# A change to a kernel

A Trainium2 kernel in raw Bass. Each change is traced through the code before it is run; then its result is given, and at the end why.

## The inputs

From the reference program:

~~~python
D_MODEL = 2048
BATCH = 1
SEQ = 256
DEPTH = 1
CTX_LEN = 256
GRID_W = 64
HEAD_DIM = 128
DA_HEADS = 8
DA_HALF = HEAD_DIM // 2
MLA_HEADS = 8
MLA_NOPE = 128
MLA_ROPE = 64
MLA_V = 128
Q_RANK = 384
KV_RANK = 256
ROPE_DIM = 64
ROPE_BASE = 10000.0
D_FF = 5632
CONV_W = 3
N_MOD = 6
EPS = 1e-6
Q_BLOCK = 128
DA_WIDTH = DA_HEADS * HEAD_DIM
MLA_WIDTH = MLA_HEADS * MLA_V
MIX_WIDTH = DA_WIDTH + MLA_WIDTH
MLA_QK = MLA_NOPE + MLA_ROPE
IN_WIDTH = 3 * DA_WIDTH + Q_RANK + KV_RANK + MLA_ROPE
DA_SCALE = 1.0 / math.sqrt(DA_HALF)
MLA_SCALE = 1.0 / math.sqrt(MLA_QK)
DEPTH_2 = 2
DN_QK_HEADS = 8
DN_V_HEADS = 16
DN_DK = 128
DN_DV = 128
DN_CONV = 4
DN_CHUNK = 64
SW_HEADS = 8
SW_PATTERNS = ((128, 1), (512, 4), (2048, 16))
SW_GROUPS = 3
SW_BLOCK = 128
ROPE_THETA = 500000.0
ROPE_DIM_2 = HEAD_DIM // 4
SC_WIDTH = 3072
SC_CONV = 3
A_Q = DN_QK_HEADS * DN_DK
A_K = DN_QK_HEADS * DN_DK
A_V = DN_V_HEADS * DN_DV
A_Z = A_V
B_Q = SW_GROUPS * SW_HEADS * HEAD_DIM
B_Z = B_V
def setup_inputs(seed=0):
    out = dict(first_inputs(seed))
    for name, value in second_inputs(seed + 1).items():
        if name != "x":
            out[name + "_2"] = value
    return out
def setup_inputs(seed=0):
    import zlib
    import numpy as np
    out = dict(_drawn_inputs(seed))
    spreads = {}
    factors = {'norm1_w': 4.827,
     'q_norm_w': 8.0,
     'kv_norm_w': 8.0,
     'lambda_q1': 4.41,
     'lambda_q2': 64.0,
     'lambda_k2': 3.883,
     'subln_w': 3.724,
     'conv_b': 8.0,
     'norm2_w': 4.902}
    for name, (base, spread) in spreads.items():
        noise = np.random.default_rng([zlib.crc32(name.encode()), seed]).standard_normal(out[name].shape)
        drawn = base * np.exp(spread * noise) if base else spread * noise
        out[name] = __import__('jax').numpy.asarray(drawn.astype(out[name].dtype))
    for name, factor in factors.items():
        out[name] = (out[name] * factor).astype(out[name].dtype)
    return out
~~~

## The kernel

This version passes the check below. Parts that the changes do not touch are left out, as marked.

~~~python
import math
from contextlib import ExitStack
import numpy as np
import concourse.bass as bass
from concourse import mybir
F32 = mybir.dt.float32
F32R = mybir.dt.float32r
ALU = mybir.AluOpType
ACT = mybir.ActivationFunctionType
AX = mybir.AxisListType.X
P = 128
SEQ = 256
TILES = SEQ // P
D = 2048
KT = D // P
CHUNK = 512
# ... lines 17 to 21 left out
HD = 128
# ... lines 23 to 32 left out
DA_SCALE = 1.0 / math.sqrt(HALF)
MLA_SCALE = 1.0 / math.sqrt(NOPE + ROPE)
LAMBDA_INIT = 0.8 - 0.6 * math.exp(-0.3 * 0)
N_MOD = 6
DN_QK, DN_V, DN_D = 8, 16, 128
DN_CHUNK = 64
SW_GROUPS, SW_HEADS = 3, 8
# ... lines 40 to 44 left out
W_BQ = SW_GROUPS * SW_HEADS * HD
W_RAW = DN_V * DN_D + W_BQ + 3 * SW_HEADS * HD
SW_SCALE = HD ** -0.5
# ... lines 48 to 69 left out
        self.engine, self.sem, self.n, self.loop_at = engine, sem, 0, None
# ... lines 71 to 73 left out
        i, first, per_turn, start = self.loop_at
# ... lines 75 to 77 left out
    def done(self, instruction):
        self.n += 1
        instruction.then_inc(self.sem, 1)
        if self.loop_at is None:
            self.engine.wait_ge(self.sem, self.n)
        else:
            i, first, per_turn, _ = self.loop_at
            self.engine.wait_ge(self.sem, (i - first) * per_turn + self.n)
class Layer:
    def __init__(self, w, chunks, groups, pieces, accs, k0=0, both=False):
        self.w, self.chunks, self.groups, self.k0, self.both = w, chunks, groups, k0, both
# ... lines 89 to 94 left out
def build_program(nc, A, out):
    with ExitStack() as ctx:
        sems = {}
        def sem(name):
            if name not in sems:
                sems[name] = ctx.enter_context(nc.semaphore(name))
            return sems[name]
# ... lines 102 to 129 left out
        X = place("X", [P, TILES, D])
# ... lines 131 to 134 left out
        ident = place("ident_sb", [P, P])
# ... lines 136 to 144 left out
        ps = ctx.enter_context(nc.psum_tensor("ps", [P, 8, CHUNK], F32))
        pos = 0
        C = {}
# ... lines 148 to 194 left out
        def load_piece(sp, L, p, kt, n_k, c_at, ncols=CHUNK, i=None, step=0):
# ... lines 196 to 202 left out
        def load_chunk(sp, L, n, c_at, ncols=CHUNK, i=None, step=0, skip=0):
# ... lines 204 to 206 left out
        def split_hi(act, L, n, g, ncols=CHUNK, i=None, step=0):
# ... lines 208 to 211 left out
            nc.scalar.activation(w_hi[s][:, 0:n_k, 0:ncols], raw[s][:, 0:n_k, 0:ncols], ACT.Copy
                                 ).then_inc(sem("hi_done"), 1)
        def split_lo(dve, L, n, g, ncols=CHUNK, i=None, step=0):
# ... lines 215 to 220 left out
        def split_chunk(split, eng, L, n, ncols=CHUNK, i=None, step=0, hooks={}, skip=0):
# ... lines 222 to 233 left out
        def matmul_chunk(pe, L, n, c, acts, ncols=CHUNK, i=None, step=0, cstep=0, hooks={}, by_tile=False):
# ... lines 235 to 279 left out
        def chunk_done(eng, L, n, i=None, step=0):
            eng.wait_ge(sem("piece_used"), at(L.p0 + (n + 1) * L.per, i, step))
        def tile_of(buf, first=0):
# ... lines 283 to 316 left out
        def ada_sp(sp):
# ... lines 318 to 320 left out
            sp.dma_start(ident[:], A["const_ident"]).then_inc(sem("cols_in"), 16)
# ... lines 322 to 360 left out
        def ada_out(dve, chain, M):
            part, c = divmod(ADA_ORDER[M], ADA_COLS)
# ... lines 363 to 367 left out
            if part == 1:
                nc.vector.tensor_tensor(scol[:], both, pair(C["b_s1"]), ALU.add).then_inc(sem("cols_out"), 1)
                dve.wait_ge(sem("cols_out"), M + 1)
                chain.done(nc.vector.scalar_tensor_tensor(m1[:, kt, :], scol[:], 1.0, pair(C["norm1_w"]), ALU.add, ALU.mult))
            else:
                nc.vector.tensor_tensor(sh1[:, kt, :], both, pair(C["b_sh1"]), ALU.add).then_inc(sem("cols_out"), 1)
                dve.wait_ge(sem("cols_out"), M + 1)
        def z_place(j):
            quarter, r = divmod(j, 4)
# ... lines 377 to 380 left out
        def z_flip(pe, j):
# ... lines 382 to 386 left out
            for k in range(2):
                c = slice((kt + k) * P, (kt + k + 1) * P)
                for t in range(TILES):
                    src, right = (ctx_in[t][:, c], diag_c[:, t, :]) if of_ctx else (X[:, t, c], diag[:, t, :])
                    last = nc.tensor.matmul(ps[:, 7, (k * TILES + t) * P:(k * TILES + t + 1) * P], src, right,
                                            start=True, stop=True)
            last.then_inc(sem("flip_t"), 1)
        def z_copy(act, j):
            act.wait_ge(sem("flip_t"), j + 1)
            nc.scalar.activation(z_tile(j).rearrange("p k s -> p (k s)"), ps[:, 7, :], ACT.Copy).then_inc(sem("z_done"), 1)
# ... lines 397 to 399 left out
        def h_form(dve, j):
# ... lines 401 to 404 left out
            for k in range(2):
                last = nc.vector.tensor_scalar(tmp_f(j)[:, k, :], z_tile(j)[:, k, :], m1[:, kt + k, int(of_ctx):int(of_ctx) + 1],
                                               sh1[:, kt + k, int(of_ctx):int(of_ctx) + 1], ALU.mult, ALU.add)
# ... lines 408 to 412 left out
        def h_high(act, j):
            act.wait_ge(sem("flip_f"), j + 1)
            nc.scalar.activation(h_split(j)[0], tmp_f(j), ACT.Copy).then_inc(sem("flip_hi"), 1)
# ... lines 416 to 507 left out
        FLIPS = {"h": KT, "lat": 7, "mix": KT // 2, "n2": KT // 2, "n3": KT // 2,
                 "mix2": MIX_KT // 2, "n4": KT // 2}
        FLIP_BANKS = {"mix": 4, "n3": 4, "mix2": 2, "n4": 4}
# ... lines 511 to 524 left out
        def square_part(act, name, src, n, t, k, group=0, junk=None):
# ... lines 526 to 531 left out
        def x_squares(act, name, L, n, tiles=range(TILES)):
# ... lines 533 to 539 left out
        def sum_parts(dve, name, s_at, squares, group=0):
            dve.wait_ge(sem("norm_ss"), squares_until(name, squares))
            nc.vector.reduce_sum(stat[:, s_at:s_at + TILES], part[:, 8 * group:8 * group + 8].rearrange("p (t n) -> p t n", t=TILES),
                                 AX).then_inc(sem("x_part"), 1)
        def root_act(act, name, k, s_at, n=TILES):
            act.wait_ge(sem("x_part"), x_part_until("n3" if name == "fn" else name, k))
            nc.scalar.activation(stat[:, s_at:s_at + n], stat[:, s_at:s_at + n], ACT.Sqrt, bias=C["eps2" if name == "n3" else "eps"],
                                 scale=1.0 / D).then_inc(sem("norm_rms"), 1)
        def root_table(act, i):
            nc.scalar.activation(stat[:, 28 + i:29 + i], C["eps"], ACT.Sqrt)
        def norm_stats_act(act, name, srcs, n_ch, s_at):
# ... lines 551 to 554 left out
            nc.scalar.activation(stat[:, s_at:s_at + len(srcs)], stat[:, s_at:s_at + len(srcs)], ACT.Sqrt,
                                 bias=C["eps"], scale=1.0 / n_ch).then_inc(sem("norm_rms"), 1)
        sq = place("sq_scratch", [P, D], at=S0)
        def sq_scratch(n):
            return sq[:, 0:n]
        def norm_diag_dve(dve, name, n, s_at, chain, diag=diag):
            wait_rms(dve, name)
            chain.done(nc.vector.reciprocal(stat[:, s_at:s_at + n], stat[:, s_at:s_at + n]))
            for t in range(n):
                last = nc.vector.tensor_scalar(diag[:, t, :], ident[:], stat[:, s_at + t:s_at + t + 1], None, ALU.mult)
# ... lines 565 to 578 stand in the diff
            for j in range(n_pairs):
                flip_pair(pe, name, src, right, j)
        def flip_hooks(pe, L, name, src, right, first_wait, ready=None, first=0):
            n_pairs = FLIPS[name]
            flipped = [first]
            def until(n):
                while flipped[0] < min(n, n_pairs):
                    if ready:
                        ready(pe, flipped[0])
                    flip_pair(pe, name, src, right, flipped[0])
# ... lines 589 to 598 left out
        def flip_dve(dve, name, n_pairs, scale, shift, hi, lo, hooks={}):
# ... lines 600 to 604 left out
            for j in range(n_pairs):
# ... lines 606 to 610 left out
                for k in range(2):
# ... lines 612 to 614 left out
                    if shift is None:
                        last = nc.vector.tensor_scalar(f, src, scale(kt), None, ALU.mult)
                    else:
                        last = nc.vector.tensor_scalar(f, src, scale(kt), shift(kt), ALU.mult, ALU.add)
# ... lines 619 to 624 left out
        def flip_hi(act, name, pairs, scale, hi):
            for j in pairs:
                act.wait_ge(sem("flip_t"), flips_before(name) + j + 1)
                for k in [slice(0, 2)] if name in ("mix", "mix2") else [slice(0, 1), slice(1, 2)]:
                    last = nc.scalar.activation(hi[:, 2 * j + k.start:2 * j + k.stop, :], flipped_pair(name, j)[:, k, :], ACT.Copy,
                                                scale=scale(2 * j + k.start))
                last.then_inc(sem("flip_hi"), 1)
        def flip_lo(dve, name, pairs, scale, hi, lo):
            for j in pairs:
                dve.wait_ge(sem("flip_hi"), flips_before(name) + j + 1)
                for k in [slice(0, 2)] if name in ("mix", "mix2") else [slice(0, 1), slice(1, 2)]:
                    kt = slice(2 * j + k.start, 2 * j + k.stop)
                    last = nc.vector.scalar_tensor_tensor(lo[:, kt, :], flipped_pair(name, j)[:, k, :], scale(kt.start),
                                                          hi[:, kt, :].bitcast(F32), ALU.mult, ALU.subtract)
                last.then_inc(sem("flip_lo"), 1)
        def flip_act(act, name, n_pairs, hi):
            for j in range(n_pairs):
                act.wait_ge(sem("flip_f"), copies_before(name) + j + 1)
                nc.scalar.activation(hi[:, 2 * j:2 * j + 2, :], tmp_f(j), ACT.Copy).then_inc(sem("flip_hi"), 1)
# ... lines 644 to 647 left out
        def c_of(name, first=0):
# ... lines 649 to 691 left out
        def late_load(sp, n):
# ... lines 693 to 696 left out
            M, r = divmod(n, UNITS)
# ... lines 698 to 722 left out
        def proj_hi(act, p):
# ... lines 724 to 732 left out
            nc.scalar.activation(w_hi[s][:, 0:n_k, 0:ncols], raw[p % RAW_PROJ][:, 0:n_k, 0:ncols], ACT.Copy
# ... lines 734 to 748 left out
        def store_act(act, j):
# ... lines 750 to 762 left out
            nc.scalar.activation(stg[0][:, :, 0:w], ps[:, proj_pair(c):proj_pair(c) + 2, 0:w], ACT.Copy
# ... lines 764 to 787 left out
        def lat_stats(act, is_q):
# ... lines 789 to 794 left out
            nc.scalar.activation(cols, cols, ACT.Sqrt, bias=C["eps"], scale=1.0 / n).then_inc(sem("lat_rms"), 1)
# ... lines 796 to 807 left out
        def lat_flip(pe, ms):
# ... lines 809 to 811 left out
            for k, m in enumerate(ms):
                for t in range(TILES):
                    last = nc.tensor.transpose(ps[:, 7, (k * TILES + t) * P:(k * TILES + t + 1) * P], lat_source(m, t)[0], ident[:])
# ... lines 815 to 829 left out
        def lat_high(act, ms):
            for m in ms:
                act.wait_ge(sem("flip_f"), LAT0 + m + 1)
                nc.scalar.activation(lat_hi[m][:], lat_f[m % 2][:], ACT.Copy).then_inc(sem("flip_hi"), 1)
# ... lines 834 to 846 left out
        def late_unit(dve, chain, n):
            M, r = divmod(n, UNITS)
# ... lines 849 to 851 left out
            for k in range(2):
# ... lines 853 to 855 left out
                elif k == 0:
                    chain.done(nc.vector.scalar_tensor_tensor(acc, w, cs, acc, ALU.mult, ALU.add))
                else:
                    nc.vector.scalar_tensor_tensor(acc, w, cs, acc, ALU.mult, ALU.add).then_inc(sem("late_used"), 1)
            dve.wait_ge(sem("late_used"), n + 1)
        def late_total(pe, M):
            pe.wait_ge(sem("late_used"), UNITS * (M + 1))
            part, c = divmod(LATE_ORDER[M], ADA_COLS)
# ... lines 864 to 871 left out
        def late_out(dve, chain, M):
            part, c = divmod(LATE_ORDER[M], ADA_COLS)
# ... lines 874 to 881 left out
            nc.vector.tensor_tensor(C[name][:, kt], ps[:, 6, 0:2 * CT:2], C["b_" + name][:, kt], ALU.add
                                    ).then_inc(sem("cols_out"), 1)
            if part == 4 and c == ADA_COLS - 1:
                dve.wait_ge(sem("cols_out"), N_ADA + M + 1)
                chain.done(nc.vector.scalar_tensor_tensor(C["m2"], C["s2"], 1.0, C["norm2_w"], ALU.add, ALU.mult))
        def gate_out(dve, which, bank):
            dve.wait_ge(sem("gate_b_in"), 16 * (which + 1))
            nc.vector.tensor_tensor(gate_rows[which][0:CT, :], ps[0:CT, bank, :], gate_bias[which][0:CT, :],
                                    ALU.add).then_inc(sem("gate_row"), 1)
# ... lines 891 to 912 left out
        def tile_list(tiles, first, k0=0):
# ... lines 914 to 990 left out
        def att_load_qk(eng, h, i=None):
# ... lines 992 to 1003 left out
            for d, s_ in zip(dsts, srcs):
                eng.dma_start(d, tok(s_)).then_inc(sem(f"at_qk_in{par}"), 16)
# ... lines 1006 to 1033 left out
        def g2_add(dve, kt, c):
# ... lines 1035 to 1042 left out
            else:
                last = nc.vector.scalar_tensor_tensor(acc, w, cs, acc, ALU.mult, ALU.add)
# ... lines 1045 to 1092 left out
        def rotate(chain, name, parts, i=None):
            for b, (x, c, s_) in enumerate(parts):
# ... lines 1095 to 1101 left out
                for h in range(2):
                    for t in range(x.shape[1]):
                        last = nc.gpsimd.tensor_tensor(m1[:, t, :, h, :], halves(x)[:, t, :, 1 - h, :],
                                                       halves(s_)[:, t, :, h, :], ALU.mult)
            chain.done(last)
            for b, (x, c, s_) in enumerate(parts):
# ... lines 1108 to 1111 left out
        def att_rope(pool, chain, h, i=None):
# ... lines 1113 to 1164 left out
        def bank(h, t):
# ... lines 1166 to 1200 left out
        def over_heads(eng, emit, chain=None, per=0):
# ... lines 1202 to 1241 left out
        def att_kT(act, h, i=None):
# ... lines 1243 to 1245 left out
            nc.scalar.activation(kT[par][:], ps[:, 5, :], ACT.Copy).then_inc(sem("at_kT"), 1)
        def att_exp(act, u, i=None):
# ... lines 1248 to 1252 left out
            for j in range(1 if latent else 2):
                last = nc.scalar.activation(ex[par][:, j, :], ps[:, bank(u // 2, par) if latent else 2 * par + j, :], ACT.Exp,
                                            bias=mx[par][:, 2 + j:3 + j], scale=MLA_SCALE if latent else DA_SCALE,
# ... lines 1256 to 1283 left out
        def sub_rms(act):
            act.wait_ge(sem("at_dve"), 3)
            nc.scalar.activation(ssum[:], ssum[:], ACT.Sqrt, bias=C["eps"], scale=1.0 / HD).then_inc(sem("act_once"), 1)
        def att_max(dve, chain, u, i=None):
# ... lines 1288 to 1295 left out
        def att_weights(dve, chain, u, i=None):
# ... lines 1297 to 1324 left out
        def lambda_dve(dve, chain):
            dve.wait_ge(sem("lam_in"), 16 * 4)
            chain.done(nc.vector.tensor_tensor(lam_in[:, 0:4:2, :], lam_in[:, 0:4:2, :], lam_in[:, 1:4:2, :], ALU.mult))
            nc.vector.reduce_sum(lamt[:, 2:4], lam_in[:, 0:4:2, :], AX).then_inc(sem("at_dve"), 1)
# ... lines 1329 to 1331 left out
        def lambda_act(act):
            act.wait_ge(sem("at_dve"), 1)
            nc.scalar.activation(lamt[:, 0:2], lamt[:, 2:4], ACT.Exp).then_inc(sem("act_once"), 1)
# ... lines 1335 to 1381 left out
        def residual(dve, chain, L, n, m, scaled=False):
# ... lines 1383 to 1395 left out
        def residual_tile(dve, chain, L, m, t, scaled=False):
# ... lines 1397 to 1424 left out
        def scale_act(act):
# ... lines 1426 to 1429 left out
            for i in range(2):
                nc.scalar.activation(fw_g[i][:], fw_g[i][:], ACT.Sqrt, bias=C["eps"]).then_inc(sem("fw_g"), 1)
# ... lines 1432 to 1446 left out
        mix = (tile_of(b_hi), tile_of(b_lo))
# ... lines 1448 to 1460 left out
        def presplit(split, eng, L, first=0, n=3, w=CHUNK):
# ... lines 1462 to 1483 left out
        for L in UP:
# ... lines 1485 to 1517 left out
        def up_conv(dve, chain, q, j, i=None):
# ... lines 1519 to 1549 left out
        def up_hi(act, q, j, i=None):
# ... lines 1551 to 1553 left out
            nc.scalar.activation(b_tiles(b_hi, j, i), ff, ACT.Copy).then_inc(sem("ff_hi"), 1)
# ... lines 1555 to 1576 left out
        def up_dve(dve, chain, q, skip, first_hooks={}):
# ... lines 1578 to 1586 left out
        def down_pe(pe, q):
# ... lines 1588 to 1595 left out
            for n in range(4):
                matmul_chunk(pe, L, n, L.c0 + n, [mix], hooks={first: own_inputs} if n == 0 else {}, by_tile=q == 1 and n == 3)
# ... lines 1598 to 1726 left out
        def cv_copy(act, s):
# ... lines 1728 to 1732 left out
            nc.scalar.activation(stg[s % 2][:], ps[:, a:a + 2, :], ACT.Copy).then_inc(freed, 1)
        def cv_flip(pe, s):
# ... lines 1735 to 1741 left out
            for k in range(CT):
                for t in range(TILES):
                    last = nc.tensor.transpose(ps[:, 4 + k // 2, (k % 2) * SEQ + t * P:(k % 2) * SEQ + (t + 1) * P],
                                               stg[s % 2][:, t, k * P:(k + 1) * P], ident[:])
            last.then_inc(sem("cv_flip"), 1)
        def causal_conv(dve, chain, weights, taps):
            src = [ps[:, 4 + k // 2, (k % 2) * SEQ:(k % 2 + 1) * SEQ] for k in range(CT)]
            for back in range(taps):
                for k in range(CT):
# ... lines 1751 to 1753 left out
                    else:
                        last = nc.vector.scalar_tensor_tensor(ff[:, k, back:SEQ], src[k][:, 0:SEQ - back], w,
                                                              ff[:, k, back:SEQ], ALU.mult, ALU.add)
# ... lines 1757 to 1770 left out
        def cv_back(pe, s):
# ... lines 1772 to 1775 left out
            for t in range(TILES):
                for k in range(CT):
                    last = nc.tensor.transpose(ps[:, 6 + t, k * P:(k + 1) * P], ff[:, k, t * P:(t + 1) * P], ident[:])
# ... lines 1779 to 1795 left out
        def raw_store(act, s):
# ... lines 1797 to 1802 left out
            nc.scalar.activation(stg[s % 2][:], ps[:, a:a + 2, :], ACT.Silu if m in GATED else ACT.Copy).then_inc(freed, 1)
            act.wait_ge(freed, count)
            act.dma_start(tok(RAW[:, m * CHUNK:(m + 1) * CHUNK]), stg[s % 2][:]).then_inc(sem(f"hy_stored{s % 2}"), 16)
        def blk_head(q, lag):
            h, odd = divmod(q - BLK_F - lag, 2)
# ... lines 1808 to 1840 left out
        def hyb_dve_at(dve, chain, s, g, steps):
# ... lines 1842 to 1864 left out
            if q == Q_END - 2:
# ... lines 1866 to 1869 left out
                for c in range(2):
                    for b in range(2):
                        last = nc.vector.memset(vn[c][b][:], 0.0)
# ... lines 1873 to 1917 left out
        def gates_act_1(act):
# ... lines 1919 to 1922 left out
            nc.scalar.activation(G["t0"][:], G["az_"][:], ACT.Exp, scale=-1.0).then_inc(sem("g_act"), 1)
            nc.scalar.activation(a_log[:], a_log[:], ACT.Exp).then_inc(sem("g_act"), 1)
            act.wait_ge(sem("g_act"), 3)
            nc.scalar.activation(G["sp"][:], G["t0"][:], ACT.Ln, bias=1.0).then_inc(sem("g_act"), 1)
        def gates_act_2(act):
            act.wait_ge(sem("g_dve"), 3)
            nc.scalar.activation(G["eg"][:], G["gc"][:], ACT.Exp).then_inc(sem("g_act"), 1)
            nc.scalar.activation(egl[:], egl[:], ACT.Exp).then_inc(sem("g_act"), 1)
            nc.scalar.activation(G["ekd"][:], G["t1"][:], ACT.Exp).then_inc(sem("g_act"), 1)
            act.wait_ge(sem("qk_ss"), 4)
            nc.scalar.activation(r_qk[:], r_qk[:], ACT.Sqrt, bias=C["eps"]).then_inc(sem("g_act"), 1)
# ... lines 1934 to 1945 left out
        def gates_flip(pe):
            pe.wait_ge(sem("g_dve"), 3)
            pe.wait_ge(sem("cv_out"), 4)
            for t in range(TILES):
                last = nc.tensor.transpose(ps[0:NH, 6, t * P:(t + 1) * P], G["gc"][:, t, :], ident[:])
# ... lines 1951 to 1956 left out
        def gates_dve_2(dve):
# ... lines 1958 to 1960 left out
            nc.vector.tensor_tensor(G["z"][:], g_in[:, :, NH:], dt, ALU.add).then_inc(sem("g_dve"), 1)
        def gates_dve_3(dve, chain):
            dve.wait_ge(sem("g_act"), 5)
            chain.done(nc.vector.scalar_tensor_tensor(G["sp"][:], G["z"][:], 0.0, G["sp"][:], ALU.max, ALU.add))
# ... lines 1965 to 2016 left out
        def blk_flip(pe, h):
# ... lines 2018 to 2020 left out
            for j in range(2):
                for t in range(TILES):
                    last = nc.tensor.transpose(ps[:, 4, (2 * j + t) * P:(2 * j + t + 1) * P], dq[h % 2][:, j, t], ident[:])
# ... lines 2024 to 2037 left out
        def blk_copy(act, h):
# ... lines 2039 to 2041 left out
            nc.scalar.activation(dqkT[h % 2][:].rearrange("p j s -> p (j s)"), ps[:, 4, :], ACT.Copy).then_inc(sem("blk_T"), 1)
        def blk_exp(act, h):
            act.wait_ge(sem("blk_diff"), h + 1)
            nc.scalar.activation(dec[:], dmax[:], ACT.Exp, scale=-1.0)
            nc.scalar.activation(decT[:], dmin[:], ACT.Exp).then_inc(sem("blk_dec"), 1)
# ... lines 2047 to 2060 left out
        def blk_masked(dve, chain, h):
# ... lines 2062 to 2066 left out
            def prod(bank):
                return ps[:, bank, 0:P].rearrange("p (t j) -> p t j", t=TILES).unsqueeze(1).to_broadcast(blk_shape)
# ... lines 2069 to 2112 left out
        q_g, k_b = ([put(f"{n}{i}", tile4) for i in range(2)] for n in ("q_g", "k_b"))
        st = [put(f"state{i}", [P, 2, DN_D]) for i in range(2)]
        vn1 = [put(f"vn1{b}", [P, 2, DN_D]) for b in range(2)]
        put = region(B0, B0 + SOLVE_BYTES)
        long_b = {(c, n): put(f"{n}0{c}", tile4) for names in (("ub", "qb", "k_d", "v_b"), ("q_gT", "wTn")) for c in range(2)
                  for n in names}
        vn = [[put(f"vn0{b}", [P, 2, DN_D]) for b in range(2)], vn1]
        w_blocks = [region(W0 + at_, W0 + at_ + PIECE_BYTES) for at_ in (0, 4 * PIECE_BYTES, PIECE_BYTES)]
        long_w = {(c, n): w_blocks[(6 * c + j) // 4](f"{n}1{c}", tile4) for c in range(2)
# ... lines 2122 to 2127 stand in the diff
        sk_in = [put(f"sw_k{i}", [P, TILES, HD]) for i in range(2)]
        put = region(W0 + 2 * PIECE_BYTES, W0 + 3 * PIECE_BYTES)
        sqkT = [put(f"sw_T{i}", [P, 2 * CHUNK]) for i in range(2)]
        put = region(W0 + 6 * PIECE_BYTES, W0 + 7 * PIECE_BYTES)
        sw_mask = put("sw_mask", [P, TILES, WQ])
        sv_in = [put(f"sw_v{i}", [P, TILES, HD]) for i in range(2)]
        put = region(W0 + 3 * PIECE_BYTES, W0 + 4 * PIECE_BYTES)
        sw_s = [put(f"sw_s{i}", [P, WQ]) for i in range(2)]
        sw_pT = [put(f"sw_pT{i}", [P, TILES, P]) for i in range(2)]
# ... lines 2137 to 2140 left out
        sw_m0 = put_s2("sw_m0", [P, TILES, SW_GROUPS + 1, RD])
        sw_m1 = put_s2("sw_m1", [P, TILES, SW_GROUPS + 1, RD])
        smx = [put_s2(f"smx{i}", [P, 8]) for i in range(2)]
        N_UNIT = 2 * SW_HEADS
        FILLS = {1: ((0, 0),), 2: ((0, 1), (1, 0)), 3: ((1, 1),)}
        def step_of(s, c):
            k, n = divmod(s, STEPS)
            return 2 * k + c, n, n // 2, n % 2, long_[k % 2]
        def rows_of(b):
            return slice(b * DN_CHUNK, (b + 1) * DN_CHUNK)
# ... lines 2151 to 2159 left out
        def blocks_load(sp, h):
            k, c = divmod(h, 2)
# ... lines 2162 to 2168 left out
                sp.wait_ge(sem("dl_o"), 2 * STEPS * (k - 1))
            for n, m in (("ub", UM), ("qb", QM)):
                for b in range(2):
                    sp.dma_start(long_[k % 2][c, n][rows_of(b), :, :, rows_of(b)],
                                 m[2 * h:2 * h + 2, :, rows_of(b), :].rearrange("v t p j -> p v t j")
                                 ).then_inc(sem(f"dl_blocks{c}"), 16)
        def sw_load_qk(sp, h):
# ... lines 2176 to 2178 left out
            for g in range(SW_GROUPS):
# ... lines 2180 to 2183 left out
        def sw_load_v(sp, h):
# ... lines 2185 to 2187 left out
            for dst, c0 in ((sv_in, D + W_BQ + SW_HEADS * HD), (z_b, W_RAW - SW_HEADS * HD)):
# ... lines 2189 to 2193 left out
        def joint_sp(sp):
# ... lines 2195 to 2201 left out
            sp.dma_start(sw_mask[:], A["const_sw_mask"]).then_inc(sem("sw_mask_in"), 16)
            sp.wait_ge(sem("piece_used"), HO.p0)
            sw_load_v(sp, 0)
            for s in range(SLOTS):
                k, n = divmod(s, STEPS)
# ... lines 2207 to 2223 left out
        def dl_scale(pool, h):
            k, c = divmod(h, 2)
# ... lines 2226 to 2234 left out
                pool.wait_ge(sem("dl_o"), 2 * STEPS * (k - 1))
# ... lines 2236 to 2239 left out
            nc.gpsimd.tensor_tensor(long_[k % 2][c, "v_b"][:], sc_v[c][:].rearrange("p t v d -> p v t d"), f("beta"), ALU.mult)
            nc.gpsimd.tensor_tensor(long_[k % 2][c, "k_d"][:], k_, f("f_kd"), ALU.mult).then_inc(sem("dl_scaled"), 1)
        def sw_rope(pool, chain, h):
# ... lines 2243 to 2247 left out
            for t in range(TILES):
                q_, k_ = sq_in[par][:, t, :, 0:RD], sk_in[par][:, t, 0:RD]
                cq = sw_c[:, t, :].unsqueeze(1).to_broadcast([P, SW_GROUPS, RD])
                nc.gpsimd.tensor_tensor(sw_m0[:, t, 0:SW_GROUPS], q_, cq, ALU.mult)
                nc.gpsimd.tensor_tensor(sw_m0[:, t, SW_GROUPS], k_, sw_c[:, t, :], ALU.mult)
                for j in range(2):
                    a, b = slice(j * f, (j + 1) * f), slice((1 - j) * f, (2 - j) * f)
                    sn = sw_n[:, t, a].unsqueeze(1).to_broadcast([P, SW_GROUPS, f])
                    nc.gpsimd.tensor_tensor(sw_m1[:, t, 0:SW_GROUPS, a], q_[:, :, b], sn, ALU.mult)
                    last = nc.gpsimd.tensor_tensor(sw_m1[:, t, SW_GROUPS, a], k_[:, b], sw_n[:, t, a], ALU.mult)
            chain.done(last)
            for t in range(TILES):
                nc.gpsimd.tensor_tensor(sq_in[par][:, t, :, 0:RD], sw_m0[:, t, 0:SW_GROUPS], sw_m1[:, t, 0:SW_GROUPS], ALU.add)
                last = nc.gpsimd.tensor_tensor(sk_in[par][:, t, 0:RD], sw_m0[:, t, SW_GROUPS], sw_m1[:, t, SW_GROUPS], ALU.add)
# ... lines 2262 to 2264 left out
            pool.wait_ge(sem("dl_out"), 2 * STEPS * (k + 1))
# ... lines 2266 to 2286 left out
        def sw_flip(pe, h, part):
# ... lines 2288 to 2290 left out
            for j in range(2):
                for t in range(TILES):
                    src = sq_in[par][:, t, 2 * part + j] if 2 * part + j < SW_GROUPS else sk_in[par][:, t]
                    last = nc.tensor.transpose(ps[:, 6, j * SEQ + t * P:j * SEQ + (t + 1) * P], src, ident[:])
            last.then_inc(sem("sw_flip"), 1)
        def dl_flip(pe, h, part):
            k, c = divmod(h, 2)
# ... lines 2298 to 2302 left out
            for v in range(2):
                for t in range(TILES):
                    o = ps[:, 6, (2 * v + t) * P:(2 * v + t + 1) * P]
                    if part == 0:
                        last = nc.tensor.transpose(o, q_g[c][:, v, t], ident[:])
                    else:
                        last = nc.tensor.matmul(o, k_b[c][:, v, t], L[c, "ub"][:, v, t], start=True, stop=True)
            last.then_inc(sem("dl_flip"), 1)
        def fills_in(s):
            k, n = divmod(s, STEPS)
# ... lines 2313 to 2324 left out
                pe.wait_ge(sem(f"{kind}_T"), sum(f[0] == kind for f in BANK_ORDER[:n]))
        def fill_pe(pe, fill):
            kind, h, part = fill
            (sw_flip if kind == "sw" else dl_flip)(pe, h, part)
        def dl_new(pe, s, c):
            h, n, t, b, L = step_of(s, c)
            if s:
                pe.wait_ge(sem("dl_state"), 2 * (s - 1) + c + 1)
            if n == 0:
# ... lines 2334 to 2350 stand in the diff
                o = ps[:, 2 + c, v * P:(v + 1) * P]
                if n:
                    nc.tensor.matmul(o, L[c, "q_gT"][:, v, t], st[c][:, v], start=True, stop=False)
                last = nc.tensor.matmul(o, L[c, "qb"][:, v, t], vn[c][b][:, v], start=n == 0, stop=True)
            last.then_inc(sem("dl_o"), 1)
        def sw_scores(pe, u):
            h, t = divmod(u, 2)
# ... lines 2358 to 2382 stand in the diff
                fill_pe(pe, fill)
            for s in (N_HYB - 2, N_HYB - 1):
                freed, count = acc_freed(s)
                pe.wait_ge(freed, count)
            for s in range(SLOTS):
                sw_fills, dl_fills = fills_in(s)
                dl_new(pe, s, 0)
                dl_new(pe, s, 1)
                dl_rest(pe, s, 0)
# ... lines 2392 to 2407 left out
            pe.wait_ge(sem("dl_out"), 2 * SLOTS)
            pe.wait_ge(sem("dl_state"), 2 * SLOTS)
        def mix2_source(kt, t):
            return o_all[:, t, kt * P:(kt + 1) * P] if kt < DN_V else y_b[:, t, (kt - DN_V) * P:(kt - DN_V + 1) * P]
        def mix2_flip(pe, j):
            mix2_ready(pe, j)
            flip_pair(pe, "mix2", mix2_source, lambda t: ident[:], j)
        def fill_act(act, fill):
# ... lines 2416 to 2419 left out
            if kind == "sw":
                if h >= 2:
                    act.wait_ge(sem("sw_sc"), 2 * (h - 1))
                nc.scalar.activation(sqkT[h % 2][:, part * CHUNK:(part + 1) * CHUNK], ps[:, 6, :], ACT.Copy).then_inc(sem("sw_T"), 1)
            else:
                k, c = divmod(h, 2)
# ... lines 2426 to 2428 left out
                    act.wait_ge(sem("dl_o"), 2 * STEPS * (k - 1))
                dst = long_[k % 2][c, "wTn" if part else "q_gT"]
                nc.scalar.activation(dst[:].rearrange("p v t s -> p (v t s)"), ps[:, 6, :], ACT.Copy, scale=-1.0 if part else 1.0
                                     ).then_inc(sem("dl_T"), 1)
        def dl_out(act, s, c):
            h, n, t, b, _ = step_of(s, c)
            act.wait_ge(sem("dl_o"), 2 * s + c + 1)
            nc.scalar.activation(o_all[rows_of(b), t, 2 * h * DN_D:2 * (h + 1) * DN_D], ps[rows_of(b), 2 + c, 0:2 * DN_D], ACT.Copy
# ... lines 2437 to 2449 stand in the diff
            raw_store(act, N_HYB - 1)
            for fill in FIRST_FILLS[2:4]:
                fill_act(act, fill)
            for s in range(SLOTS):
                sw_fills, dl_fills = fills_in(s)
                dl_out(act, s, 0)
                dl_out(act, s, 1)
                for fill in sw_fills:
                    fill_act(act, fill)
                if s:
                    sw_wT(act, s - 1)
# ... lines 2461 to 2463 left out
                    act.wait_ge(sem("dl_o"), 2 * SLOTS)
# ... lines 2465 to 2468 left out
            flip_hi(act, "mix2", (0, 1), mix2_scale, b_hi)
            sw_wT(act, N_UNIT - 1)
            presplit(split_hi, act, HO, 1, 2)
            flip_hi(act, "mix2", (2,), mix2_scale, b_hi)
# ... lines 2473 to 2475 left out
        def out_root(act, sums, heads):
            act.wait_ge(sem("out_dve"), sums)
            nc.scalar.activation(ss_a[:, :, heads], ss_a[:, :, heads], ACT.Sqrt, bias=C["eps"], scale=1.0 / DN_D).then_inc(sem("act_once"), 1)
        def dl_value(dve, s, c):
            h, n, t, b, _ = step_of(s, c)
            dve.wait_ge(sem("dl_new"), 2 * s + c + 1)
            if s >= 2:
                dve.wait_ge(sem("dl_o"), 2 * (s - 2) + c + 1)
            nc.vector.tensor_copy(vn[c][b][rows_of(b)].rearrange("p v d -> p (v d)"), ps[rows_of(b), c, 0:2 * DN_D]
                                  ).then_inc(sem("dl_vn"), 1)
        def dl_state(dve, s, c):
            h, n, t, b, _ = step_of(s, c)
            dve.wait_ge(sem("dl_o"), 2 * s + c + 1)
# ... lines 2489 to 2495 stand in the diff
                    decay = egl[:, n, 2 * h + v:2 * h + v + 1]
                    last = nc.vector.scalar_tensor_tensor(st[c][:, v], st[c][:, v], decay, u, ALU.mult, ALU.add)
            last.then_inc(sem("dl_state"), 1)
        def sw_mask_max(dve, chain, u):
            par = u % 2
# ... lines 2501 to 2517 stand in the diff
            nc.vector.scalar_tensor_tensor(y_b[:, t, h * HD:(h + 1) * HD], ps[:, 7, SEQ:SEQ + HD], smx[t][:, 3:4], z_b[h % 2][:, t],
                                           ALU.mult, ALU.mult).then_inc(sem("sw_o"), 1)
        def out_sum(dve, k):
            dve.wait_ge(sem("out_pool"), 2 * k + 1)
            nc.vector.reduce_sum(ss_a[:, :, 4 * k:4 * k + 4], sq_o[:].rearrange("p t (h d) -> p t h d", d=DN_D), AX
                                 ).then_inc(sem("out_dve"), 1)
        def zero_blocks(dve, par):
            for c in range(2):
                for n in ("ub", "qb"):
                    last = nc.vector.memset(long_[par][c, n][:], 0.0)
            last.then_inc(sem("dl_zero"), 1)
        def joint_dve(dve, chain):
            for s in range(SLOTS):
                k, n = divmod(s, STEPS)
# ... lines 2532 to 2553 left out
            flip_lo(dve, "mix2", (0,), mix2_scale, b_hi, b_lo)
            sw_weights(dve, chain, N_UNIT - 1)
            flip_lo(dve, "mix2", (1,), mix2_scale, b_hi, b_lo)
            presplit(split_lo, dve, HO, 0, 1)
            flip_lo(dve, "mix2", (2,), mix2_scale, b_hi, b_lo)
# ... lines 2559 to 2579 left out
        def plain_residual_tile(dve, L, t):
            c = L.c0 + 3
            tile_done(dve, L, 3, t)
            last = nc.vector.tensor_tensor(x_cols(3, t), x_cols(3, t), ps[:, acc_pair(c) + t, :], ALU.add)
            last.then_inc(sem(f"acc_free{c % 2}" if t else "x_part"), 1)
        def plain_residual(dve, L, n):
# ... lines 2586 to 2588 left out
            nc.vector.tensor_tensor(X[:, :, cols], X[:, :, cols], ps[:, acc_pair(c):acc_pair(c) + 2, :], ALU.add
                                    ).then_inc(sem(f"acc_free{c % 2}"), 1)
        def plain_pe(pe, L, skip_wait=None):
            for n in range(4):
                matmul_chunk(pe, L, n, L.c0 + n, [mix], hooks=skip_wait if n == 0 and skip_wait else {}, by_tile=n == 3)
        def plain_sp(sp, L, skip=0):
# ... lines 2595 to 2597 left out
        def mix2_hi(act):
            return {g: (lambda pairs=pairs: flip_hi(act, "mix2", pairs, mix2_scale, b_hi)) for g, pairs in MIX2_NEXT.items()}
        def mix2_lo(dve):
            return {g: (lambda pairs=pairs: flip_lo(dve, "mix2", pairs, mix2_scale, b_hi, b_lo)) for g, pairs in MIX2_NEXT.items()}
        def plain_act(act, L, skip, norm, hooks={}):
            for n in range(4):
                own = {5: lambda: x_squares(act, norm, L, n - 1)} if n else hooks
                if L is HO and n == 1:
                    own[1] = lambda: flip_hi(act, "mix2", MIX2_LAST, mix2_scale, b_hi)
                split_chunk(split_hi, act, L, n, skip=skip if n == 0 else 0, hooks=own)
            root_table(act, 1 if norm == "n4" else 2)
        def plain_dve(dve, L, skip, hooks={}):
            for n in range(4):
                own = {3: lambda: plain_residual(dve, L, n - 1)} if n else hooks
                if L is HO and n == 1:
                    own[1] = lambda: flip_lo(dve, "mix2", MIX2_LAST, mix2_scale, b_hi, b_lo)
# ... lines 2614 to 2629 left out
        def sc_c(act, i=None):
# ... lines 2631 to 2633 left out
            nc.scalar.activation(stg[0][:], sc_acc(0), ACT.Copy).then_inc(sc_freed(0), 1)
# ... lines 2635 to 2638 left out
        def sc_b(act, i=None):
# ... lines 2640 to 2642 left out
            nc.scalar.activation(stg[1][:], sc_acc(2), ACT.Copy).then_inc(sc_freed(2), 1)
# ... lines 2644 to 2649 left out
        def sc_flip(pe, i, first=False):
# ... lines 2651 to 2653 left out
            for j in range(2):
                for k in range(CT):
                    for t in range(TILES):
                        last = nc.tensor.transpose(
                            ps[:, 4 + 2 * j + k // 2, (k % 2) * SEQ + t * P:(k % 2) * SEQ + (t + 1) * P],
                            stg[j][:, t, k * P:(k + 1) * P], ident[:])
# ... lines 2660 to 2667 left out
        def sc_hi(act, i):
            act.wait_ge(sem("sc_mul"), i)
            nc.scalar.activation(b_hi[:, bass.ds(i * CT - CT, CT), :], ff, ACT.Copy).then_inc(sem("sc_hi"), 1)
# ... lines 2671 to 2735 left out
        def last_dve(dve, chain):
            for t in range(TILES):
# ... lines 2738 to 2740 left out
                nc.vector.reduce_sum(r, part[:, 4 * t:4 * t + 4], AX).then_inc(sem("x_part"), 1)
# ... lines 2742 to 2779 left out
        def _(act):
# ... lines 2781 to 2783 left out
            for g in range(3):
                presplit(split_hi, act, WO, g, g + 1)
                if g < 2:
                    flip_hi(act, "mix", (2 * g, 2 * g + 1), mix_scale, b_hi)
# ... lines 2788 to 2819 left out
        def _(dve):
# ... lines 2821 to 2824 left out
            for g in range(3):
                presplit(split_lo, dve, WO, g, g + 1)
                if g < 2:
                    flip_lo(dve, "mix", (2 * g, 2 * g + 1), mix_scale, b_hi, b_lo)
# ... lines 2829 to 2870 left out
        def _(pe):
# ... lines 2872 to 2874 left out
            wo_pe(pe, flip_hooks(pe, WO, "mix", lambda kt, t: o_all[:, t, kt * P:(kt + 1) * P], lambda t: ident[:],
# ... lines 2876 to 2882 left out
            plain_pe(pe, HO, flip_hooks(pe, HO, "mix2", mix2_source, lambda t: ident[:], lambda: None, mix2_ready, len(MIX2_FIRST)))
# ... lines 2884 to 2915 left out
def packed(inputs):
    def columns(v):
        return np.asarray(v).reshape(-1, P).T
# ... lines 2919 to 2938 left out
~~~

## The check

Each version is built for the chip and then run in the instruction-level simulator with its race detector on. The run must end, and the outputs must be finite and agree with the reference within bounds. A version can fail by a data race, a semaphore race, a deadlock, NaN or inf, wrong values, a read of memory that it has not written, or a refusal by the build. The simulator fills memory that was never written with NaN and refuses most reads of bytes that still belong to an earlier tile.

## Change 1, to the kernel above

~~~diff
--- before.py
+++ after.py
@@ -565,14 +565,14 @@
             last.then_inc(sem("norm_diag"), 1)
         def flip_pair(pe, name, src, right, j):
             n_banks = FLIP_BANKS[name] if name in FLIP_BANKS else 2
+            flip = nc.tensor.transpose if name in ("mix", "mix2") else (lambda o, x, r: nc.tensor.matmul(o, x, r, start=True, stop=True))
             if j >= n_banks and name in FLIP_BANKS:
                 pe.wait_ge(sem("flip_lo"), flips_before(name) + j - n_banks + 1)
             elif j >= n_banks:
                 pe.wait_ge(sem("flip_f"), copies_before(name) + j - 1)
             for k in range(2):
                 for t in range(TILES):
-                    last = nc.tensor.matmul(ps[:, 4 + j % n_banks, (k * TILES + t) * P:(k * TILES + t + 1) * P],
-                                            src(2 * j + k, t), right(t), start=True, stop=True)
+                    last = flip(ps[:, 4 + j % n_banks, (k * TILES + t) * P:(k * TILES + t + 1) * P], src(2 * j + k, t), right(t))
             last.then_inc(sem("flip_t"), 1)
         def flip_pe(pe, name, src, n_pairs, right, first_wait):
             first_wait()
@@ -2122,6 +2122,8 @@
                   for j, n in enumerate(("ub", "qb", "k_d", "v_b", "q_gT", "wTn"))}
         long_ = [long_b, long_w]
         WQ = SW_GROUPS * SEQ
+        def seen_keys(t):
+            return (t + 1) * P
         RD = 32
         put = region(W0 + 5 * PIECE_BYTES, W0 + 6 * PIECE_BYTES)
         sq_in = [put(f"sw_q{i}", [P, TILES, SW_GROUPS, HD]) for i in range(2)]
@@ -2334,17 +2336,20 @@
                 pe.wait_ge(sem("dl_scaled"), h + 1)
             if n == 1:
                 pe.wait_ge(sem("dl_T"), 4 * (h // 2 + 1))
-            for v in range(2):
-                o = ps[:, c, v * P:(v + 1) * P]
-                last = nc.tensor.matmul(o, L[c, "ub"][:, v, t], L[c, "v_b"][:, v, t], start=True, stop=n == 0)
-                if n:
-                    last = nc.tensor.matmul(o, L[c, "wTn"][:, v, t], st[c][:, v], start=False, stop=True)
+            if b == 0:
+                for v in range(2):
+                    last = nc.tensor.matmul(ps[:, c, v * P:(v + 1) * P], L[c, "ub"][:, v, t], L[c, "v_b"][:, v, t], start=v == 0,
+                                            stop=True, skip_group_check=v == 1)
+            if n:
+                for v in range(2):
+                    last = nc.tensor.matmul(ps[rows_of(b), c, v * P:(v + 1) * P], L[c, "wTn"][:, v, t, rows_of(b)], st[c][:, v],
+                                            start=False, stop=True, skip_group_check=True)
             last.then_inc(sem("dl_new"), 1)
         def dl_rest(pe, s, c):
             h, n, t, b, L = step_of(s, c)
             pe.wait_ge(sem("dl_vn"), 2 * s + c + 1)
             for v in range(2):
-                nc.tensor.matmul(ps[:, c, SEQ + v * P:SEQ + (v + 1) * P], L[c, "k_d"][:, v, t], vn[c][b][:, v], start=True, stop=True)
+                nc.tensor.matmul(ps[:, 2 + c, SEQ + v * P:SEQ + (v + 1) * P], L[c, "k_d"][:, v, t], vn[c][b][:, v], start=True, stop=True)
             if s:
                 pe.wait_ge(sem("dl_out"), 2 * (s - 1) + c + 1)
             for v in range(2):
@@ -2358,25 +2363,26 @@
             pe.wait_ge(sem("sw_T"), 2 * h + 2)
             if u:
                 pe.wait_ge(sem("sw_masked"), u)
-            T = sqkT[h % 2]
+            T, w = sqkT[h % 2], seen_keys(t)
             for g in range(SW_GROUPS):
-                last = nc.tensor.matmul(ps[:, 4 + g // 2, (g % 2) * SEQ:(g % 2 + 1) * SEQ],
-                                        T[:, g * SEQ + t * P:g * SEQ + (t + 1) * P], T[:, SW_GROUPS * SEQ:], start=True, stop=True)
+                bank, first = divmod(g * w, CHUNK)
+                last = nc.tensor.matmul(ps[:, 4 + bank, first:first + w], T[:, g * SEQ + t * P:g * SEQ + (t + 1) * P],
+                                        T[:, SW_GROUPS * SEQ:SW_GROUPS * SEQ + w], start=True, stop=True)
             last.then_inc(sem("sw_sc"), 1)
         def sw_wflip(pe, u):
             pe.wait_ge(sem("sw_w"), u + 1)
             if u:
                 pe.wait_ge(sem("sw_o"), u)
-            for t in range(TILES):
-                last = nc.tensor.transpose(ps[:, 7, t * P:(t + 1) * P], sw_s[u % 2][:, t * P:(t + 1) * P], ident[:])
+            for k in range(u % 2 + 1):
+                last = nc.tensor.transpose(ps[:, 7, k * P:(k + 1) * P], sw_s[u % 2][:, k * P:(k + 1) * P], ident[:])
             last.then_inc(sem("sw_wflip"), 1)
         def sw_pv(pe, u):
             par = (u // 2) % 2
             pe.wait_ge(sem("sw_wT"), u + 1)
             pe.wait_ge(sem(f"sw_v_in{par}"), 32 * (u // 4 + 1))
-            for t in range(TILES):
-                last = nc.tensor.matmul(ps[:, 7, SEQ:SEQ + HD], sw_pT[u % 2][:, t], sv_in[par][:, t], start=t == 0,
-                                        stop=t == TILES - 1)
+            for k in range(u % 2 + 1):
+                last = nc.tensor.matmul(ps[:, 7, SEQ:SEQ + HD], sw_pT[u % 2][:, k], sv_in[par][:, k], start=k == 0,
+                                        stop=k == u % 2)
             last.then_inc(sem("sw_pv"), 1)
         def joint_pe(pe):
             for fill in FIRST_FILLS[2:4]:
@@ -2437,13 +2443,15 @@
                                  ).then_inc(sem("dl_out"), 1)
         def sw_exp(act, u):
             act.wait_ge(sem("sw_max"), u + 1)
-            nc.scalar.activation(sw_s[u % 2][:], sw_s[u % 2][:], ACT.Exp, bias=smx[u % 2][:, 1:2], scale=SW_SCALE,
+            s_ = sw_s[u % 2][:, 0:SW_GROUPS * seen_keys(u % 2)]
+            nc.scalar.activation(s_, s_, ACT.Exp, bias=smx[u % 2][:, 1:2], scale=SW_SCALE,
                                  accum_out=smx[u % 2][:, 2:3]).then_inc(sem("sw_exp"), 1)
         def sw_wT(act, u):
             act.wait_ge(sem("sw_wflip"), u + 1)
             if u >= 2:
                 act.wait_ge(sem("sw_pv"), u - 1)
-            nc.scalar.activation(sw_pT[u % 2][:].rearrange("p k q -> p (k q)"), ps[:, 7, 0:SEQ], ACT.Copy).then_inc(sem("sw_wT"), 1)
+            w = seen_keys(u % 2)
+            nc.scalar.activation(sw_pT[u % 2][:].rearrange("p k q -> p (k q)")[:, 0:w], ps[:, 7, 0:w], ACT.Copy).then_inc(sem("sw_wT"), 1)
         def joint_act(act):
             for fill in FIRST_FILLS[:2]:
                 fill_act(act, fill)
@@ -2489,7 +2497,7 @@
             if s:
                 dve.wait_ge(sem("dl_state"), 2 * (s - 1) + c + 1)
             for v in range(2):
-                u = ps[:, c, SEQ + v * P:SEQ + (v + 1) * P]
+                u = ps[:, 2 + c, SEQ + v * P:SEQ + (v + 1) * P]
                 if n == 0:
                     last = nc.vector.tensor_copy(st[c][:, v], u)
                 else:
@@ -2501,17 +2509,21 @@
             dve.wait_ge(sem("sw_sc"), u + 1)
             if u >= 2:
                 dve.wait_ge(sem("sw_wflip"), u - 1)
-            nc.vector.tensor_tensor(sw_s[par][:], ps[:, 4:6, :].rearrange("p a n -> p (a n)")[:, 0:WQ], sw_mask[:, par, :], ALU.add
+            w = seen_keys(par)
+            s_ = sw_s[par][:, 0:SW_GROUPS * w]
+            nc.vector.tensor_tensor(s_.rearrange("p (g k) -> p g k", k=w),
+                                    ps[:, 4:6, :].rearrange("p a n -> p (a n)")[:, 0:SW_GROUPS * w].rearrange("p (g k) -> p g k", k=w),
+                                    sw_mask[:, par, :].rearrange("p (g k) -> p g k", k=SEQ)[:, :, 0:w], ALU.add
                                     ).then_inc(sem("sw_masked"), 1)
             dve.wait_ge(sem("sw_masked"), u + 1)
-            chain.done(nc.vector.reduce_max(smx[par][:, 0:1], sw_s[par][:], AX))
+            chain.done(nc.vector.reduce_max(smx[par][:, 0:1], s_, AX))
             nc.vector.tensor_scalar(smx[par][:, 1:2], smx[par][:, 0:1], -SW_SCALE, None, ALU.mult).then_inc(sem("sw_max"), 1)
         def sw_weights(dve, chain, u):
-            s_ = sw_s[u % 2]
+            s_, w = sw_s[u % 2], seen_keys(u % 2)
             dve.wait_ge(sem("sw_exp"), u + 1)
             nc.vector.reciprocal(smx[u % 2][:, 3:4], smx[u % 2][:, 2:3])
-            chain.done(nc.vector.tensor_tensor(s_[:, 0:SEQ], s_[:, 0:SEQ], s_[:, SEQ:2 * SEQ], ALU.add))
-            nc.vector.tensor_tensor(s_[:, 0:SEQ], s_[:, 0:SEQ], s_[:, 2 * SEQ:3 * SEQ], ALU.add).then_inc(sem("sw_w"), 1)
+            chain.done(nc.vector.tensor_tensor(s_[:, 0:w], s_[:, 0:w], s_[:, w:2 * w], ALU.add))
+            nc.vector.tensor_tensor(s_[:, 0:w], s_[:, 0:w], s_[:, 2 * w:3 * w], ALU.add).then_inc(sem("sw_w"), 1)
         def sw_out(dve, u):
             h, t = divmod(u, 2)
             dve.wait_ge(sem("sw_pv"), u + 1)
~~~

### Trace

1. Hunks in the diff's order.
 - `flip_pair`: "mix"/"mix2" use `nc.tensor.transpose`; banks `4 + j % n_banks`.
 - `seen_keys(t)`: new helper, 128 or 256.
 - `dl_new`: `ub`@`v_b` only when `b == 0`; `wTn` limited to 64 columns and 64 output partitions, added without start; bank c.
 - `dl_rest`: the `k_d` product moves from bank c to bank 2+c, columns 256..511.
 - `sw_scores`, `sw_wflip`, `sw_pv`: narrower for even u; banks 4, 5, 7.
 - `sw_exp`, `sw_wT`: narrower ACT operands.
 - `dl_state`: reads u from bank 2+c.
 - `sw_mask_max`, `sw_weights`: narrower DVE operands.

2. `flip_pair`. The old call was `matmul(out, src, right, start=True, stop=True)`, which gives src.T @ right. For "mix" and "mix2" the printed callers pass `lambda t: ident[:]`, so the result is src.T either way. `lat_flip` and `sw_flip` already use `transpose(out, in, ident[:])` into `ps`. Banks, pieces and the `flip_t` increment are the same. The other names get a lambda with the old call. Closed.

3. `dl_new`, loop by hand. `step_of` gives n, t = n//2, b = n%2.
 - n=0, b=0: v=0 writes bank c columns 0..127 with start; v=1 writes columns 128..255 without start. The Trainium skill's PSUM page says the first clears the bits of the whole bank in the written quadrants, so v=1 finds clear bits and overwrites. `last` is set.
 - n=1, b=1: the first block is skipped; `wTn` adds to partitions 64..127. Bits there were set at n=0, if nothing cleared bank c in between.
 - n=2, b=0: a fresh start, then `wTn` adds to partitions 0..63. n=3 is like n=1.
 A b=1 step always has n >= 1, so `last` exists in every case.

4. Does anything clear or overwrite bank c between b=0 and b=1? The old `k_d` product used `start=True` in bank c and would have cleared the bits; it is now in bank 2+c. `dl_value` only reads, and engine reads do not alter the bits. The other printed users of the joint phase write banks 4 to 7. The sum survives, and `dl_value` reads `ps[rows_of(b), c, 0:2 * DN_D]`, exactly the rows finished in that step. Values close. An M of 64 from partition 64 starts on a legal column tile.

5. Order on bank c. `dl_new(s, c)` at b=0 writes what `dl_value(s-1, c)` may read on DVE. `dl_rest(s-1, c)` held PE on `dl_vn >= 2(s-1)+c+1` first, so that read is complete. `dl_state` no longer touches bank c. Closed.

6. Order on bank 2+c by bytes. The `k_d` write at s covers columns 256..511. Their last reader is `dl_state(s-1, c)`, and `dl_new(s, c)` on PE waited `dl_state >= 2(s-1)+c+1`. At s=0, `joint_pe` waits `acc_freed` for the last two hybrid chunks. The `o` products write columns 0..255 after the `dl_out` wait. A later `start=True` in the bank clears bits, not data, and `k_d` is complete in one matmul. Byte overlap closes.

7. Order on bank 2+c by bank. Which engines are in bank 2+c, and what separates them? The PSUM page says two engines in one bank × quadrant at once collide, disjoint columns and read against read included.
 First pair, ACT against DVE at the same step. `dl_out(s, c)` waits `dl_o >= 2s+c+1` and reads `ps[rows_of(b), 2 + c, 0:2 * DN_D]`. `dl_state(s, c)` waits the same `dl_o` and then only DVE's own `dl_state`, and reads `ps[:, 2 + c, SEQ + ...]` over all partitions. At s=0, c=0 both are released by `dl_o = 1`; ACT reads partitions 0..63 of bank 2 and DVE reads 0..127 of bank 2. Neither function waits on the other. Before the change DVE read bank 0 here.

8. Second pair, PE against ACT. In `dl_rest(s, c)` the `k_d` matmuls are issued after `dl_vn >= 2s+c+1` and before `pe.wait_ge(sem("dl_out"), 2 * (s - 1) + c + 1)`. Take s=1, c=0: does `dl_vn >= 3` imply `dl_out >= 1`? `dl_vn` 3 follows `dl_new` 3, which needs `dl_state >= 1`, which needs `dl_o >= 1`. None of these counts `dl_out`. `dl_value(1, 0)` adds no `dl_o` wait while s < 2. So this chain alone does not put ACT's read of bank 2 for step 0 before PE's write of columns 256..511 of bank 2 with start. At a middle step s=5 too, the chain reaches `dl_o` of step 4, not `dl_out` of step 4. At the last step the chain is unchanged; the final waits come after it.
 The old `k_d` write was in bank c, whose reader was covered by `dl_vn`, and the `dl_out` wait stood before the first write to bank 2+c. The move took the write across that guard.

9. Could omitted lines order these? Parts of `joint_act` and `joint_dve` are left out, as is the start of `dl_rest`'s caller after `dl_rest(pe, s, 0)`. The printed `joint_act` loop issues `dl_out(s, 0)` and `dl_out(s, 1)` first in each step. PE's loop issues `dl_new(s, 0)`, `dl_new(s, 1)`, `dl_rest(s, 0)`; a `fill_pe` between steps could wait on an ACT semaphore. An omitted wait in DVE's loop cannot be ruled out, though the printed bodies hold none.

10. `sw_scores`. Even u: w=128, `divmod(g*128, 512)` gives bank 4 at 0, 128, 256. Odd u: w=256 gives bank 4 at 0 and 256, bank 5 at 0. No output crosses a bank. `sw_mask_max` reads the flattened two banks from 0 to 3w, exactly those columns, and the mask as `(g k)` with k=256 cut to w. All three views are [P, 3, w].

11. Are dropped keys already masked? Tile 0 holds queries 0..127 and drops keys 128..255, all in the future; the mask contents are not printed, but causal windows give those a zero weight. `sw_exp` sums 3w columns, `sw_weights` adds columns w..2w and 2w..3w into 0..w. The layout agrees with the scores.

12. `sw_wflip`, `sw_wT`, `sw_pv`. Even u: one transpose into bank 7 columns 0..127, ACT copies 128 columns, and one product has start and stop at k=0. Odd u: two of each, start at k=0 and stop at k=1. `sw_pT[0]`'s second half is neither written nor read. `sw_wflip` waits `sw_o` and `sw_pv` waits `sw_wT`, so bank 7 stays serialised. Closed.

13. Weighing. Values, written bits, byte overlap and semaphore counts all close. What remains is bank 2+c: `k_d` matmuls now precede the `dl_out` wait (step 8), and `dl_out` and `dl_state` are released by the same `dl_o` count with no order between them (step 7). The read pair is likely to coincide at the first step. The forecast is a PSUM bank conflict. The doubt is whether the detector works by bank or only by overlapping bytes, since the bytes are disjoint.

Verdict before the run: it fails with a data race (chance of passing: 42 in 100).

### Result

The version failed with a data race.

~~~text
PsumBankConflict: PSUM bank conflict (core 0): Activation READ(ps) and the earlier DVE READ(ps) both use PSUM bank 2, partitions 0-31, and nothing orders them: the earlier instruction is DVE instruction #1463 and engine Activation is only synchronized with DVE instructions through #1456.
Prior Instruction I-7703 : DVE TensorCopy out=[dt.float32@state0_205_set+128:[[256, 128], [1, 128]]] in=[dt.float32@ps_set+1408:[[4096, 128], [1, 128]]]  update:S[dl_state]++1
Current Instruction I-4093 : ACT Activation wait:S[dl_o]>=1 out=[dt.float32@o_all_137_set:[[4096, 64], [1, 256]]] in=[dt.float32@ps_set+1024:[[4096, 64], [1, 256]], 0, 1, 0] func=ActivationFunctionType.Copy  update:S[dl_out]++1
~~~

## Trying a fix

Step 7 names this pair: ACT's `dl_out`, at `dl_o` 1, and DVE's `dl_state` TensorCopy #1463, both in bank 2, partitions 0-31. Returning `k_d` to bank c removes it; its start must spare the bits that `wTn` needs at b=1.

~~~diff
--- before.py
+++ after.py
@@ -2350,5 +2350,6 @@
             pe.wait_ge(sem("dl_vn"), 2 * s + c + 1)
             for v in range(2):
-                nc.tensor.matmul(ps[:, 2 + c, SEQ + v * P:SEQ + (v + 1) * P], L[c, "k_d"][:, v, t], vn[c][b][:, v], start=True, stop=True)
+                nc.tensor.matmul(ps[:, c, SEQ + v * P:SEQ + (v + 1) * P], L[c, "k_d"][:, v, t], vn[c][b][:, v], start=b == 1,
+                                 stop=True, skip_group_check=b == 0)
             if s:
                 pe.wait_ge(sem("dl_out"), 2 * (s - 1) + c + 1)
@@ -2498,5 +2499,5 @@
                 dve.wait_ge(sem("dl_state"), 2 * (s - 1) + c + 1)
             for v in range(2):
-                u = ps[:, 2 + c, SEQ + v * P:SEQ + (v + 1) * P]
+                u = ps[:, c, SEQ + v * P:SEQ + (v + 1) * P]
                 if n == 0:
                     last = nc.vector.tensor_copy(st[c][:, v], u)
~~~

At b=0 the `ub` start clears bank c over all 128 partitions, so `k_d` overwrites columns 256..511 without start and keeps the bits for `wTn` at b=1. At b=1 `wTn` is finished and read before `k_d` starts, and the next use of the bank starts afresh. The `dl_vn` and `dl_state` waits separate PE from DVE, and in the joint loop ACT leaves bank c alone. No count changes. The remaining risk is a second fault elsewhere in the change. Chance of passing: 86 in 100.

The patched version passed the check.

The run confirms that returning `k_d` and its `dl_state` read to bank c clears the conflict; the patched version was not run on a chip. This cures the fault. It adds no wait and gives up the move to bank 2+c, keeping the half-width `wTn` products and the narrowed keys. The alternative is a wait for `dl_out` at 2s+c+1 in `dl_state`; `dl_new`'s wait on `dl_state` would then also put ACT's read before PE's next `k_d` write. It was not run. Step 8's pair had no run of its own.

## Why change 1 failed

The Trainium skill's PSUM page gives the rule: two engines may not use one bank × quadrant unordered, reads included. Before the change, DVE read bank c while ACT read bank 2+c. A chip would be harmed too if the reads overlap in time: the page reports ScalarE-read with VectorE-read raising `PSUM_COLLISION` on 20 of 20 executes, with mostly wrong data. This kernel on a chip: not run.

The trace in hindsight. Step 7 decided it. Step 4 is false in "The other printed users of the joint phase write banks 4 to 7": the `o` products write `ps[:, 2 + c, ...]`, banks 2 and 3. The conclusion about bank c stands. Recounts of steps 7 and 10 hold.

Step 13's doubt is settled: the checker judges by bank, since the bytes were disjoint. The message does not name step 8's PE against ACT pair; in the patched version the `dl_out` wait again precedes the first write to bank 2+c in each step. Steps 9 and 11 leaned on left-out lines and an unprinted mask; the patched version keeps the narrowed keys and passes.

To carry over. When a change moves a matmul result to another PSUM bank, list every engine that reads or writes the new bank and find what orders each pair of different engines that share a 32-partition quadrant of it, even where columns are disjoint and both only read.
